# A change to a kernel

A Trainium2 kernel in raw Bass. Each change is traced through the code before it is run; then its result is given, and at the end why.

## The inputs

From the reference program:

~~~python
D_MODEL = 1024
BATCH = 1
SEQ = 256
DEPTH = 1
POOL_WINDOWS = (2, 4, 8, 16)
N_POOL_GROUPS = len(POOL_WINDOWS)
POOL_GROUP_DIM = D_MODEL // 8
POOL_WIDTH = N_POOL_GROUPS * POOL_GROUP_DIM
SSD_WIDTH = D_MODEL
SSD_HEAD_DIM = 64
SSD_HEADS = SSD_WIDTH // SSD_HEAD_DIM
SSD_GROUPS = 2
HEADS_PER_GROUP = SSD_HEADS // SSD_GROUPS
SSD_STATE = 128
SSD_CONV = 4
SSD_CHUNK = 128
CONV_DIM = SSD_WIDTH + 2 * SSD_GROUPS * SSD_STATE
MIX_WIDTH = POOL_WIDTH + SSD_WIDTH
IN_PROJ_DIM = POOL_WIDTH + SSD_WIDTH + CONV_DIM + SSD_HEADS
PEER_HEADS = 8
PEER_TOPK = 16
N_KEYS = 128
N_EXPERTS = N_KEYS * N_KEYS
D_KEY = 256
PEER_BLOCK = 128
N_MOD = 6
EPS = 1e-6
CHUNK = 64
LRU_WIDTH = D_MODEL
LRU_HEADS = 8
LRU_HEAD_DIM = LRU_WIDTH // LRU_HEADS
LRU_CONV = 4
LRU_C = 8.0
CONV_WIDTH = D_MODEL
CONV_GROUPS = 8
CONV_K = 3
N_BRANCHES = 2
IN_COLS = 2 * LRU_WIDTH + 3 * CONV_WIDTH + N_BRANCHES * D_MODEL
PEER_NKEYS = 128
PEER_N = PEER_NKEYS * PEER_NKEYS
PEER_DKEY = 256
def setup_inputs(seed=0):
    out = dict(first_inputs(seed))
    for name, value in second_inputs(seed + 1).items():
        if name != "x":
            out[name + "_2"] = value
    return out
def setup_inputs(seed=0):
    import zlib
    import numpy as np
    out = dict(_drawn_inputs(seed))
    spreads = {}
    factors = {'norm_mix': 2.856,
     'norm_ffn': 3.074,
     'pool_b': 3.633,
     'conv_b': 3.037,
     'ssd_norm': 3.465,
     'conv_a_b_2': 2.71,
     'b_a_2': 41.267,
     'b_x_2': 28.609,
     'final_g_2': 23.828,
     'd_skip': 19.202}
    for name, (base, spread) in spreads.items():
        noise = np.random.default_rng([zlib.crc32(name.encode()), seed]).standard_normal(out[name].shape)
        drawn = base * np.exp(spread * noise) if base else spread * noise
        out[name] = __import__('jax').numpy.asarray(drawn.astype(out[name].dtype))
    for name, factor in factors.items():
        out[name] = (out[name] * factor).astype(out[name].dtype)
    return out
~~~

## The kernel

This version passes the check below. Parts that the changes do not touch are left out, as marked.

~~~python
import numpy as np
import concourse.bass as bass
from concourse import mybir
from contextlib import ExitStack
P = 128
D = 1024
KC = D // P
T = 256
TT = T // P
POOL_W = (2, 4, 8, 16)
NPOOL = len(POOL_W)
SSD_TILES = 8
XBC_TILES = 12
HEADS = 16
HPG = 8
HD = 64
CH = 128
NCH = T // CH
TAPS = 4
TAPS_B = 3
PH = 8
LISTS = 2 * PH
TOPK = 16
NKEYS = 128
CROWN = 8
NCAND = CROWN * TOPK + CROWN
EPS = 1e-6
RING = 3
BLK = KC * P
LOWEST = -3.0e38
GATE_SCALE = 4096.0
_COLS = [("c", 8), ("b_ada", 48), ("norm_mix", 8), ("norm_ffn", 8), ("pool_b", 4), ("pool_scale", 4),
# ... lines 33 to 35 left out
COL = {}
# ... lines 37 to 40 left out
NCOL = _at
CIDENT, CONES, CMASK, CIOTA = 0, P, 2 * P, 3 * P
NCONST = 4 * P
def decoder_kernel(nc, A, out):
# ... lines 45 to 49 left out
    ALU = mybir.AluOpType
    ACT = mybir.ActivationFunctionType
    AX = mybir.AxisListType
    ds = bass.ds
    ctx = ExitStack()
    with ctx:
        def sb(name, shape, dt=fp32):
            return ctx.enter_context(nc.sbuf_tensor(name, shape, dt))
        sems = {}
        def S(name):
            if name not in sems:
                sems[name] = ctx.enter_context(nc.semaphore(name))
            return sems[name]
        NORMS = ["mix", "ssd", "ffn0"]
        HALVED = ["mix"]
        NORMED = ["mix2", "ffn1"]
        SPLITS = ["mix2", "ffn1"]
        HC = KC // 2
        def normed(eng, tag, halves=2):
            eng.wait_ge(S("norm_done"), 2 * NORMED.index(tag) + halves)
        def split_ready(eng, tag, halves=2):
            eng.wait_ge(S("h_split"), 2 * SPLITS.index(tag) + halves)
        xT = sb("xT", [P, KC, T])
        h_hi = sb("h_hi", [P, KC, T], fp32r)
# ... lines 74 to 88 left out
        cact = sb("cact", [P, 8])
        epsc = sb("epsc", [P, 1])
# ... lines 91 to 96 left out
        ps_all = ctx.enter_context(nc.psum_tensor("ps", [P, 8, 512], fp32))
        PS = [ps_all[:, i, :] for i in range(8)]
        def xs_hi(c, n=1):
            return (w_hi, w_lo)[c // HC][:, :, :].rearrange("p a b -> p (a b)")[:, c % HC * T:(c % HC + n) * T]
# ... lines 101 to 104 left out
        def col(name, i, n=1):
            a = COL[name][0] + i
            return prm[:, a:a + n]
        def region(at, *shape):
            n = int(np.prod(shape))
            v = arena[:, at:at + n]
            if len(shape) == 2:
                return v.rearrange("p (a b) -> p a b", b=shape[1])
            if len(shape) == 3:
                return v.rearrange("p (a b c) -> p a b c", b=shape[1], c=shape[2])
            return v
        ADA_DVE = (2, 3, 4, 5)
        ada_direct = region(0, 2, KC, D)
        ADA_AT = {2: (12288, 24640), 3: (12288, 24640), 4: (0, 8192), 5: (20544, 12288)}
        ADA_BANK = 7
        ADA_COLS = 64
        def ada_chunks(s, c, n=1):
            return region(ADA_AT[s][c // 4] + c % 4 * D, n * D)
        ada_acc = region(16384, 2, D)
# ... lines 124 to 130 left out
        rstd = region(32356, T)
        w_dt = region(32612, KC, HEADS)
        zeros = region(29796, T).bitcast(bf16)
        shift_sums = region(16384, KC, P)
# ... lines 135 to 167 left out
        G = arena[:, :].rearrange("p (i t) -> p i t", t=T)
# ... lines 169 to 196 left out
        ROW_BANKS = (0, 1, 6, 7)
        blocks = []
        def add(label, src, width=BLK, split=None):
            blocks.append((label, src, width, split))
        first = {}
        def mark(label):
            first[label] = len(blocks)
        TOP = 38
        GPP = 3
        def gate_turns(p):
            left = T // 4 - GPP * (p - TOP)
            return (min(2, max(0, left)), min(1, max(0, left - 2)))
# ... lines 209 to 211 left out
        for j in [*range(12 + KC, 24), *range(0, 12)]:
            add("w_in", A["w_in"][j], split="dve")
        def w_in_block(i):
            return first["w_in"] + i
        def first_tile(t):
            return PS[t // 2][:, (t % 2) * T:(t % 2 + 1) * T]
        def in_bank(i):
            return 4 + (i - KC) if i < KC + 3 else i % 3
        def mod_column(c, shift):
            at = (c // 2 * 2 + shift) * ADA_COLS
            return PS[6 + c % 2][:, at:at + ADA_COLS]
        mark("w_out")
        W_OUT = [*[("pool", i) for i in range(KC // 2)], *[("ssd", m) for m in range(KC)]]
        POOL_BANK = (4, 5, 0, 1)
        SSD_BANK = (2, 3, 4, 5, 0, 1, 2, 3)
        for kind, i in W_OUT:
            add("w_out", A[f"w_out_{kind}"][i])
        def w_out_block(kind, i):
            return first["w_out"] + W_OUT.index((kind, i))
        PAIRS = NKEYS // 2
        NBACK = PAIRS - 2
        def peer_blocks(l):
            mark(f"wq{l}")
            for j in range(LISTS):
                add("wq", A[f"wq{l}"][j], split="dve")
            mark(f"keys{l}")
            for j in range(2):
                add("keys", A[f"keys{l}"][:, j * BLK:(j + 1) * BLK])
            mark(f"exp{l}")
            for i in range(4 * PAIRS):
                add("exp", None, split="dve")
        peer_blocks(0)
        mark("w_in2")
        SECT = 7
# ... lines 246 to 256 left out
        def down_block_no(l, p):
            return first[f"exp{l}"] + 2 * p
        def up_block_no(l, j):
            return first[f"exp{l}"] + 2 * PAIRS + 2 * j
        def pair_at(j):
            return (j - 2) % PAIRS
        def more(at):
            return at[0] * at[1] if at else 0
        def more_in(at):
            return at[0] * (16 * at[1] // RING) if at else 0
        def more_low(at):
            return at[0] * (at[1] // RING) if at else 0
        def more_pairs(at):
            return 6 * at[0] if at else 0
# ... lines 271 to 275 left out
        def slot(n):
            return n % RING
        def x_tok(tt):
            return ring[:, slot(up_block_no(1, PAIRS) - 3 + tt), :]
        def part_slot(n):
            return split_no[n] % RING
        def last_split(n):
            before = [m for m in range(n) if blocks[m][3]]
            return before[-RING] if len(before) >= RING else None
        def wait_parts(eng, n, at=None):
            eng.wait_ge(S(f"low{part_slot(n)}"), more_low(at) + (split_no[n] // RING + 1))
        def wait_slot(eng, n):
            m = n - RING
            if m >= 0:
                if blocks[m][3]:
                    wait_parts(eng, m)
                else:
                    eng.wait_ge(S("block_used"), m + 1)
        def make_high(act, m, at=None):
            act.wait_ge(S(f"block_in{slot(m)}"), more_in(at) + 16 * (m // RING + 1))
            if at:
                act.wait_ge(S("block_used"), more(at) + (m - RING + 1))
            elif last_split(m) is not None:
                act.wait_ge(S("block_used"), last_split(m) + 1)
            nc.scalar.activation(ring_hi[:, part_slot(m), :], ring[:, slot(m), :],
                                 ACT.Copy).then_inc(S("high"), 1)
        def make_low(eng, ns, n, at=None):
            eng.wait_ge(S("high"), more(at) + (split_no[n] + 1))
            ns.tensor_tensor(ring_lo[:, part_slot(n), :], ring[:, slot(n), :],
                             ring_hi[:, part_slot(n), :].bitcast(fp32), ALU.subtract)\
                .then_inc(S(f"low{part_slot(n)}"), 1)
        def full(eng, n):
            eng.wait_ge(S(f"block_in{slot(n)}"), 16 * (n // RING + 1))
        block = ctx.enter_context(nc.Block())
        @block.sync
        def _(sp):
            def ada_load(s, k):
                i = ADA_DVE.index(s)
                sp.dma_start(ada_chunks(s, 2 * k, 2), A["w_ada"][s][:, 2 * k * D:2 * (k + 1) * D])\
                    .then_inc(S(f"ada_in{i % 2}_{k}"), 16)
            def ada_direct_load(c):
                for s in range(2):
                    sp.dma_start(ada_direct[:, s, c, :], A[f"w_ada{s}"][:, c * D:(c + 1) * D])\
                        .then_inc(S(f"ada_in{c % 2}_{c // 2}"), 16)
            def load(n, src, width):
                wait_slot(sp, n)
                sp.dma_start(ring[:, slot(n), 0:width], src).then_inc(S(f"block_in{slot(n)}"), 16)
            def experts(l):
                def table_load(name, i2, m, at=None):
                    if at:
                        wait_parts(sp, m - RING, at)
                        src = A[f"{name}{l}"][ds(i2, 1), :, :].rearrange("a p n -> (a p) n")
                    else:
                        wait_slot(sp, m)
                        src = A[f"{name}{l}"][i2]
                    sp.dma_start(ring[:, slot(m), :], src).then_inc(S(f"block_in{slot(m)}"), 16)
                def down_loads(p, at=None):
                    for k in range(2):
                        table_load("down", more(at) + (2 * p + k), down_block_no(l, p) + k, at)
                def up_loads(j, at=None):
                    for k in range(2):
                        table_load("up", more(at) + (2 * pair_at(j) + k), up_block_no(l, j) + k, at)
                def z_load(i, at=None):
                    if i >= 3:
                        sp.wait_ge(S(f"wf_ready{l}"), more_pairs(at) + i)
                    src = A[f"z{l}"][ds(more_pairs(at) + i, 1), :, :].rearrange("a p n -> (a p) n") if at \
                        else A[f"z{l}"][i]
                    sp.dma_start(z_back[i % 3], src).then_inc(S(f"z_in{l}_{i % 3}"), 16)
# ... lines 344 to 389 left out
            while n < len(blocks):
# ... lines 391 to 395 left out
                else:
# ... lines 397 to 420 left out
                    if label == "w_out" and b == 2:
                        sp.wait_ge(S("ada_acc"), KC)
                        for k in range(4):
                            ada_load(3, k)
# ... lines 425 to 430 left out
                    if first["wq0"] < n <= first["wq0"] + 4:
                        if n == first["wq0"] + 1:
                            sp.wait_ge(S("w_out_evac"), KC)
                            sp.wait_ge(S("ada_acc"), KC + 1)
                        ada_load(5, n - first["wq0"] - 1)
                    n += 1
# ... lines 437 to 443 left out
        def _(pe):
            mm = nc.tensor.matmul
            def norm_sum(tag, bank=4):
                for c in range(KC):
                    if c % HC == 0:
                        pe.wait_ge(S("sq_ready"), 2 * HALVED.index(tag) + c // HC + 1)
                    last = mm(PS[bank][:, 0:T], ones, sq[:, c, :], start=(c == 0), stop=(c == KC - 1))
                last.then_inc(S("sumsq"), 1)
            def ada(s):
                i = ADA_DVE.index(s)
                pe.wait_ge(S("ada_acc"), KC + i)
                pe.wait_ge(S("mod_ready"), KC + i)
                for j in range(KC):
                    last = mm(PS[ADA_BANK][:, j * ADA_COLS:(j + 1) * ADA_COLS],
                              ada_acc[:, i % 2, j * P:(j + 1) * P], ones[:, 0:ADA_COLS], start=True, stop=True)
                last.then_inc(S("ada_ps"), 1)
            def product(psum, stat, move, start, stop):
                (s_hi, s_lo), (m_hi, m_lo) = stat, move
                mm(psum, s_lo, m_hi, start=start, stop=False)
                mm(psum, s_hi, m_lo, start=False, stop=False)
                return mm(psum, s_hi, m_hi, start=False, stop=stop)
            def parts(n, a, b):
                return ring_hi[:, part_slot(n), a:b], ring_lo[:, part_slot(n), a:b]
            def split_linear(n, psum, at=None, tag=None, scaled=False, chunk_sem=None, chunk_base=0, half_done=None):
                wait_parts(pe, n, at)
                for c in range(KC):
                    if tag and c % HC == 0:
                        split_ready(pe, tag, c // HC + 1)
                    if chunk_sem:
                        pe.wait_ge(S(chunk_sem), chunk_base + c + 1)
                    move = (xs_hi(c), xs_lo[:, c, :]) if scaled else (h_hi[:, c, :], h_lo[:, c, :])
                    last = product(psum, parts(n, c * P, (c + 1) * P), move, c == 0, c == KC - 1)
                    if half_done and c == HC - 1:
                        last.then_inc(S(half_done), 1)
                last.then_inc(S("block_used"), 1)
            def split_pair(n, banks, chunk_sem, chunk_base=0):
                for k in range(2):
                    wait_parts(pe, n + k)
                for c in range(KC):
                    pe.wait_ge(S(chunk_sem), chunk_base + c + 1)
                    for k in range(2):
                        last = product(PS[banks[k]][:, 0:T], parts(n + k, c * P, (c + 1) * P),
                                       (h_hi[:, c, :], h_lo[:, c, :]), c == 0, c == KC - 1)
                        if c == KC - 1:
                            last.then_inc(S("block_used"), 1)
            def linear(n, psum, src):
                full(pe, n)
                for c in range(KC):
                    last = mm(psum, ring[:, slot(n), c * P:(c + 1) * P], src[:, c, :],
                              start=(c == 0), stop=(c == KC - 1))
                last.then_inc(S("block_used"), 1)
            def keep_warm(bank, count):
                for _ in range(count):
                    mm(PS[bank][:, 0:P], ident, ones, start=True, stop=True)
            def ada_column(s, c):
                pe.wait_ge(S(f"ada_in{c % 2}_{c // 2}"), 32)
                for k in range(KC):
                    last = mm(mod_column(c, 1 - s), ada_direct[:, s, c, k * P:(k + 1) * P],
                              cact[:, k:k + 1].to_broadcast([P, ADA_COLS]), start=(k == 0), stop=(k == KC - 1))
                return last
            def shift_column(c):
                pe.wait_ge(S("ada_acc"), c)
                mm(mod_column(c, 1), shift_sums[:, c, :], ones[:, 0:ADA_COLS], start=True, stop=True)\
                    .then_inc(S("ada_ps"), 1)
            def first_products(c):
                n = w_in_block(c)
                wait_parts(pe, n)
                pe.wait_ge(S("part_split"), c + 1)
                for t in range(KC):
                    last = product(first_tile(t), parts(n, t * P, (t + 1) * P), (h_hi[:, c, :], h_lo[:, c, :]),
                                   False, c == KC - 1 and t % 2 == 1)
                    if c == KC - 1 and t % 2 == 1 and t < KC - 1:
                        last.then_inc(S("first_done"), 1)
                last.then_inc(S("block_used"), 1)
            pe.wait_ge(S("zeros_ready"), 1)
            for b in range(4):
                mm(PS[b][:, :], zeros[:, 0:P], zeros[:, :], start=True, stop=False)
            for _ in range(12):
                mm(PS[5][:, :], zeros[:, 0:P], zeros[:, :], start=True, stop=True)
            pe.wait_ge(S("cst_in"), 16)
            norm_sum("mix")
            pe.wait_ge(S("cact_ready"), 1)
            ada_column(1, 0)
            ada_column(0, 0).then_inc(S("ada_ps"), 1)
            ada_column(1, 1)
            for c in range(KC):
                first_products(c)
                if c == 0:
                    shift_column(1)
                if c + 2 < KC:
                    ada_column(1, c + 2)
                    shift_column(c + 2)
            pe.wait_ge(S("w_dt_in"), 16)
            pe.wait_ge(S("part_made"), KC)
            pe.wait_ge(S("mod_ready"), KC)
            for c in range(KC):
                last = mm(PS[7][0:HEADS, 0:T], w_dt[:, c, :], hT[:, c, :], start=(c == 0), stop=(c == KC - 1))
            last.then_inc(S("dt_ps"), 1)
            def in_product(i):
                if i == KC + 3:
                    pe.wait_ge(S("w_in_evac"), KC - 2)
                elif i > KC + 3:
                    pe.wait_ge(S("w_in_evac"), i - 2)
                split_linear(w_in_block(i), PS[in_bank(i)][:, 0:T])
            for i in range(KC, XBC_TILES + 7):
                in_product(i)
            pe.wait_ge(S("pool_in"), 32)
            for tt in range(TT):
                for g in range(NPOOL):
                    last = mm(PS[3 + tt][:, g * P:(g + 1) * P], u[:, g, tt * P:(tt + 1) * P],
                              pool_w[:, g * P:(g + 1) * P], start=True, stop=True)
            last.then_inc(S("pooled_ps"), 1)
            in_product(XBC_TILES + 7)
            pe.wait_ge(S("acs_ready"), 1)
            pe.wait_ge(S("dte_ready"), 1)
            for i, (row, c) in enumerate([(2, 0), (2, 1), (4, 0), (4, 1), (5, 0)]):
# ... lines 560 to 589 left out
            def head_rows(h):
                if h >= len(ROW_BANKS):
                    pe.wait_ge(S("dec_ready"), h - len(ROW_BANKS) + 1)
                bank = PS[ROW_BANKS[h % 4]]
                pick_head = ident[:, h:h + 1].to_broadcast([P, P])
                mm(bank[:, 0:T], pick_head, dts[:, 4, :], start=True, stop=False)
                for c in range(NCH):
                    mm(bank[:, c * CH:(c + 1) * CH], ident16[:, :], mask16[:, :], start=False, stop=(c == NCH - 1))
                mm(bank[:, T:T + CH], pick_head, dts[:, 4, CH:], start=True, stop=True).then_inc(S("rows_ps"), 1)
# ... lines 599 to 645 left out
            for c in range(KC):
                pe.wait_ge(S("chunk_sq"), c + 1)
                last = mm(PS[6][:, 0:T], ones, sq[:, c, :], start=(c == 0), stop=(c == KC - 1))
                if c == KC - 1:
                    last.then_inc(S("sumsq"), 1)
                pe.wait_ge(S("y_scaled"), c + 1)
                if c == 0:
# ... lines 653 to 657 left out
            def x_square_sum(c):
                pe.wait_ge(S("chunk_sq"), KC + c + 1)
                if c == 0:
                    pe.wait_ge(S("rms"), NORMS.index("ssd") + 1)
                last = mm(PS[6][:, 0:T], ones, sq[:, c, :], start=(c == 0), stop=(c == KC - 1))
                if c == KC - 1:
                    last.then_inc(S("sumsq"), 1)
            for m in range(1, KC):
                if m == 1:
# ... lines 667 to 680 left out
            def row_of(bank, col, tt, q):
                return mm(PS[bank][:, col:col + P], roots[:, tt, q:q + 1].to_broadcast([P, P]), ident,
                          start=True, stop=True)
            def square_sum(c, tt, rhs, bank):
                return mm(PS[bank][:, 0:rhs.shape[-1]], sq2[:, c, tt * P:(tt + 1) * P], rhs,
                          start=(c == 0), stop=(c == KC - 1))
# ... lines 687 to 733 left out
                def down_block(m, p, k, at=None):
                    split_linear(m + k, PS[4 + p % 2][:, k * T:(k + 1) * T], at)
                def down_pair(p, at=None, turns=(0, 0)):
                    if p >= 2:
                        pe.wait_ge(S(f"act_done{l}"), more_pairs(at) + (p - 1))
                    for k in range(2):
                        for i in range(turns[k]):
                            gates(GPP * (p - TOP) + k * turns[0] + i, 2 * GPP * 3 * at[0] if at else 0)
                        down_block(down_block_no(l, p), p, k, at)
                def gates(g, extra=0):
                    half = g % 2
                    pe.wait_ge(S(f"onehot{l}"), extra + (g + 1))
                    if g >= 2:
                        pe.wait_ge(S(f"g_evac{l}"), extra + (g - 1))
                    for k in range(4):
                        for part in range(2):
                            last = mm(PS[half][:, k * P:(k + 1) * P],
                                      onehot[half][:, 0, k, :, :].rearrange("p a b -> p (a b)"),
                                      weighed[half][:, part, k, :, :].rearrange("p a b -> p (a b)"),
                                      start=(part == 0), stop=(part == 1))
                    last.then_inc(S(f"g_ps{l}"), 1)
# ... lines 755 to 847 left out
                    pe.wait_ge(S("w_out2_evac"), m - 3)
                split_linear(first["w_out2"] + m, PS[m % 4][:, 0:T], chunk_sem="merged_split" if m == 0 else None)
                if m >= 1:
                    pe.wait_ge(S("squares"), 2 + m)
                    for tt in range(TT):
                        square_sum(m - 1, tt, ones[:, 0:1], 4 + tt)
            peer(1)
        @block.scalar
        def _(act):
            A_ = nc.scalar.activation
            def split_h(tag, src):
                for f in range(2):
                    normed(act, tag, f + 1)
                    A_(h_hi[:, f * HC:(f + 1) * HC, :], src[:, f * HC:(f + 1) * HC, :], ACT.Copy)\
                        .then_inc(S("h_high"), 1)
            def highs(n, count, evac):
                for j in range(count):
                    if j + RING < count:
                        make_high(act, n + j + RING)
                    evac(j)
            act.wait_ge(S("prm_in"), 16)
            A_(cact[:, :], col("c", 0, 8), ACT.Silu).then_inc(S("cact_ready"), 1)
            act.wait_ge(S("eps_ready"), 1)
            for f in range(2):
                act.wait_ge(S(f"x_in{f}"), 16)
                A_(sq[:, f * HC:(f + 1) * HC, :], xT[:, f * HC:(f + 1) * HC, :], ACT.Square)\
                    .then_inc(S("sq_ready"), 1)
            act.wait_ge(S("sumsq"), NORMS.index("mix") + 1)
            A_(rstd, PS[4][:, 0:T], ACT.Sqrt, bias=epsc[:, 0:1], scale=1.0 / D).then_inc(S("rms"), 1)
            act.wait_ge(S("pads_ready"), 1)
            make_high(act, w_in_block(0))
            def shift_terms(c):
                act.wait_ge(S(f"ada_in{c % 2}_{c // 2}"), 32)
                for k in range(HC):
                    terms = ada_direct[:, 0, c, k * P:(k + 1) * P]
                    last = A_(terms, terms, ACT.Copy, scale=cact[:, k:k + 1])
                last.then_inc(S("shift_terms"), 1)
            shift_terms(1)
            for c in range(KC):
                act.wait_ge(S("mod_ready"), c + 1)
                act.wait_ge(S("x_scaled"), c + 1)
                scale, shift = mod[:, KC + c:KC + c + 1], mod[:, c:c + 1]
                A_(h_hi[:, c, :], sq[:, c, :], ACT.Identity, scale=scale, bias=shift).then_inc(S("part_high"), 1)
                A_(hT[:, c, :], sq[:, c, :], ACT.Identity, scale=scale, bias=shift).then_inc(S("part_made"), 1)
                if c + 2 < KC:
                    shift_terms(c + 2)
                if c == 0:
                    make_high(act, w_in_block(1))
                make_high(act, w_in_block(c + 2))
            def evac_in(i):
                if i < KC - 2:
                    act.wait_ge(S("first_done"), i // 2 + 1)
                elif i == KC - 2:
                    act.wait_ge(S("block_used"), w_in_block(KC))
                else:
                    act.wait_ge(S("block_used"), w_in_block(i) + 1)
                src = first_tile(i) if i < KC else PS[in_bank(i)][:, 0:T]
                if i < 12:
                    A_(xbc[:, i, :], src, ACT.Identity, bias=col("conv_b", i),
                       scale=col("conv_w", (TAPS - 1) * XBC_TILES + i))
                    A_(xbc_in[:, i, TAPS - 1:], src, ACT.Copy).then_inc(S("w_in_evac"), 1)
                elif i < 16:
                    A_(u[:, i - 12, :], src, ACT.Copy).then_inc(S("w_in_evac"), 1)
                else:
                    A_(zs[:, i - 16, :], src, ACT.Silu).then_inc(S("w_in_evac"), 1)
                if i == 8:
                    act.wait_ge(S("dt_ps"), 1)
                    A_(dts[0:HEADS, 0, :], PS[7][0:HEADS, 0:T], ACT.Identity,
                       bias=prm[0:HEADS, COL["dt_bias"][0]:COL["dt_bias"][0] + 1]).then_inc(S("dt_evac"), 1)
                    act.wait_ge(S("dt_evac"), 1)
                    A_(dts[0:HEADS, 1, :], dts[0:HEADS, 0, :], ACT.Abs).then_inc(S("abs_done"), 1)
                    A_(lru_s[:, 1, :], col("lam", 0, 8), ACT.Abs).then_inc(S("abs_done"), 1)
                    act.wait_ge(S("abs_done"), 1)
                    A_(dts[0:HEADS, 1, :], dts[0:HEADS, 1, :], ACT.Exp, scale=-1.0).then_inc(S("exp_done"), 1)
                    A_(lru_s[0:HEADS, 0, 0:1], prm[0:HEADS, COL["a_log"][0]:COL["a_log"][0] + 1], ACT.Exp)\
                        .then_inc(S("exp_done"), 1)
                    act.wait_ge(S("abs_done"), 2)
                    A_(lru_s[:, 1, :], lru_s[:, 1, :], ACT.Exp, scale=-1.0).then_inc(S("exp_done"), 1)
                if i == 10:
                    act.wait_ge(S("one_plus"), 1)
# ... lines 928 to 933 left out
                if i == 15:
                    act.wait_ge(S("acs_ready"), 1)
                    A_(dts[0:HEADS, 5, 0:CH], dts[0:HEADS, 4, 0:CH], ACT.Exp, scale=-1.0,
                       bias=dts[0:HEADS, 4, CH - 1:CH]).then_inc(S("dte_ready"), 1)
                if i == 18:
                    act.wait_ge(S("pooled_ps"), 1)
# ... lines 940 to 963 left out
            def gated(j):
                act.wait_ge(S("y_gated"), j + 1)
                A_(sq[:, j, :], mixT[:, NPOOL + j, :], ACT.Square).then_inc(S("chunk_sq"), 1)
                A_(zs[:, j, :], mixT[:, NPOOL + j, :], ACT.Copy, scale=col("ssd_norm", j)).then_inc(S("y_scaled"), 1)
            for h in range(HEADS):
                act.wait_ge(S("rows_ps"), h + 1)
# ... lines 970 to 981 left out
            gated(KC - 1)
            act.wait_ge(S("sumsq"), NORMS.index("ssd") + 1)
            A_(rstd, PS[6][:, 0:T], ACT.Sqrt, bias=epsc[:, 0:1], scale=1.0 / D).then_inc(S("rms"), 1)
            def peer(l, x_sem):
                gelu = ACT.Gelu if l == 0 else ACT.Gelu_apprx_tanh
                if l == 0:
# ... lines 988 to 992 left out
                    make_high(act, first["wq0"] + 1)
                    act.wait_ge(S("sumsq"), NORMS.index("ffn0") + 1)
                    A_(rstd, PS[6][:, 0:T], ACT.Sqrt, bias=epsc[:, 0:1], scale=1.0 / D).then_inc(S("rms"), 1)
                    act.wait_ge(S("mod_ready"), KC + 3)
                    for c in range(KC):
# ... lines 998 to 1002 left out
                def evac_q(j):
# ... lines 1004 to 1006 left out
                    elif j == 1:
                        act.wait_ge(S("root_ms"), 2)
                        A_(roots[:, :, 0:1], roots[:, :, 0:1], ACT.Sqrt).then_inc(S("root_ready"), 1)
                    elif j == 2:
                        act.wait_ge(S("row_ps"), 2)
                        A_(rstd, PS[6][:, 0:T], ACT.Copy).then_inc(S("rows_ready"), 1)
                    elif j == 6:
                        split_h("ffn1", hT[:, :, :])
# ... lines 1015 to 1047 left out
                def gates(g, extra=0):
                    act.wait_ge(S(f"g_ps{l}"), extra + (g + 1))
                    t0 = extra * 4 + g * 4
                    dst = G[:, :, t0:t0 + 4] if isinstance(extra, int) else G[:, :, ds(t0, 4)]
                    A_(dst, PS[g % 2][:, :].rearrange("p (t i) -> p i t", t=4), ACT.Copy)\
                        .then_inc(S(f"g_evac{l}"), 1)
# ... lines 1054 to 1070 left out
                def weights_high(p, at=None, used=None):
                    act.wait_ge(S(f"wf_ready{l}"), more_pairs(at) + (p + 1))
                    if used is not None:
                        act.wait_ge(S("block_used"), more(at) + used)
                    A_(w_hi[:, p % 2, :], wf[:, p % 2, :], ACT.Copy).then_inc(S(f"w_high{l}"), 1)
                def up_pair(j, at=None):
                    m = up_block_no(l, j)
                    weights_high(j + 1, at, used=m)
                    make_high(act, m + RING, at)
                    if j < PAIRS - 2:
                        make_high(act, m + RING + 1, at)
# ... lines 1082 to 1116 left out
            for c in range(KC):
                if c % HC == 0:
                    act.wait_ge(S("x_peer0"), c // HC + 1)
                A_(xs_hi(c), xT[:, c, :], ACT.Copy, scale=gain[:, c:c + 1]).then_inc(S("xs_high"), 1)
            for f in range(2):
                A_(sq2[:, f * HC:(f + 1) * HC, :], xT[:, f * HC:(f + 1) * HC, :], ACT.Square, scale=D ** -0.5)\
                    .then_inc(S("squares"), 1)
            make_high(act, first["w_in2"] + 2)
            act.wait_ge(S("root_ms"), 1)
            A_(roots[:, :, :], roots[:, :, :], ACT.Sqrt).then_inc(S("root_ready"), 1)
            make_high(act, first["w_in2"] + 3)
            act.wait_ge(S("row_ps"), 1)
            A_(rows2, PS[6][:, :].rearrange("p (q t) -> p q t", q=2), ACT.Copy).then_inc(S("rows_ready"), 1)
            make_high(act, first["w_in2"] + 4)
            def w_in2_block(s):
                return first["w_in2"] + s if s < NIN2 else first["w_out2"] + s - NIN2
            for s in range(2, NIN2):
# ... lines 1134 to 1170 left out
                if ROOT0 <= s < ROOT0 + 2:
                    act.wait_ge(S("mult_sq"), 1)
                    half = slice((s - ROOT0) * HC, (s - ROOT0 + 1) * HC)
                    A_(th[:, half, :], th[:, half, :], ACT.Sqrt).then_inc(S("mult_ready"), 1)
            act.wait_ge(S("merged"), KC - 1)
            A_(h_hi[:, HC:KC - 1, :], gg[:, HC:KC - 1, :], ACT.Copy).then_inc(S("merged_high"), KC - 1 - HC)
# ... lines 1177 to 1179 left out
            for m in range(KC):
# ... lines 1181 to 1184 left out
                act.wait_ge(S("w_out2_evac"), m + 1)
                A_(xs_hi(m), xT[:, m, :], ACT.Copy, scale=col("norm2", m)).then_inc(S("xs_high"), 1)
                A_(sq2[:, m, :], xT[:, m, :], ACT.Square, scale=D ** -0.5).then_inc(S("squares"), 1)
            peer(1, "w_out2_evac")
        @block.vector
        def _(dve):
            v = nc.vector
            counts = {"mod_ready": KC, "ada_acc": KC - 1}
            def link(ins, signal="dve_chain", by=1):
                counts[signal] = counts.get(signal, 0) + by
                ins.then_inc(S(signal), by)
                dve.wait_ge(S(signal), counts[signal])
            TTn, TS, STT = v.tensor_tensor, v.tensor_scalar, v.scalar_tensor_tensor
            def norm_dve(tag, src, dst, scale, shift=None):
                dve.wait_ge(S("rms"), NORMS.index(tag) + 1)
                link(v.reciprocal(rstd, rstd))
                for f in range(2):
                    half = range(f * HC, (f + 1) * HC)
                    for c in half:
                        last = STT(dst[:, c, :], src[:, c, :], scale(c), rstd, ALU.mult, ALU.mult)
                    if shift is not None:
                        link(last)
                        for c in half:
                            last = TS(dst[:, c, :], dst[:, c, :], shift(c), None, ALU.add)
                    link(last, "norm_done")
            def split_low(tag, src):
                for f in range(2):
                    half = slice(f * HC, (f + 1) * HC)
                    dve.wait_ge(S("h_high"), 2 * SPLITS.index(tag) + f + 1)
                    link(TTn(h_lo[:, half, :], src[:, half, :], h_hi[:, half, :].bitcast(fp32), ALU.subtract),
                         "h_split")
            def ada_chunk(s, c):
                i = ADA_DVE.index(s)
                if c == 0 and i >= 2:
                    dve.wait_ge(S("ada_ps"), KC + i - 1)
                if c % 2 == 0:
                    dve.wait_ge(S(f"ada_in{i % 2}_{c // 2}"), 32 + 16 * (i // 2 + 1))
                acc = ada_acc[:, i % 2, :]
                if c == 0:
                    link(TS(acc, ada_chunks(s, c), cact[:, c:c + 1], None, ALU.mult))
                else:
                    link(STT(acc, ada_chunks(s, c), cact[:, c:c + 1], acc, ALU.mult, ALU.add),
                         "ada_acc" if c == KC - 1 else "dve_chain")
            def ada_out(s):
                dve.wait_ge(S("ada_ps"), KC + ADA_DVE.index(s) + 1)
                m = mod[:, s * KC:(s + 1) * KC]
                link(TTn(m, PS[ADA_BANK][:, ::ADA_COLS], col("b_ada", s * KC, KC), ALU.add), "mod_ready")
                if s == 4:
                    link(STT(m, m, 1.0, col("norm_ffn", 0, KC), ALU.add, ALU.mult))
            link(v.memset(zeros, 0.0), "zeros_ready")
            link(v.memset(epsc[:, :], EPS), "eps_ready")
            v.memset(eps2[:, 0:1], EPS)
            v.memset(eps2[:, 1:2], EPS * EPS)
            v.memset(sums_of[:, :, 0:1], 1.0)
            link(v.memset(xbc_in[:, :, 0:TAPS - 1], 0.0), "pads_ready")
            dve.wait_ge(S("prm_in"), 16)
            final_gain = col("norm_final", 0, KC)
            TTn(gain[:, :], final_gain, col("norm1", 0, KC), ALU.mult)
            link(TTn(sums_of[:, :, 1], final_gain, final_gain, ALU.mult))
            link(TS(sums_of[:, :, 1], sums_of[:, :, 1], EPS, None, ALU.add))
            dve.wait_ge(S("cact_ready"), 1)
            dve.wait_ge(S("cst_in"), 16)
            v.tensor_copy(ident16[:, :], ident)
            v.tensor_copy(mask16[:, :], mask)
            v.tensor_copy(iota16[:, :, :].rearrange("p a b -> p (a b)"), iota)
            link(v.memset(dts[:, 4, :], 0.0))
            scale_bias = col("b_ada", KC, KC)
            link(TS(scale_bias, scale_bias, 1.0, None, ALU.add))
            def low_in(i):
                make_low(dve, v, w_in_block(i))
            dve.wait_ge(S("rms"), 1)
            link(v.reciprocal(rstd, rstd))
            def shift_terms(c):
                dve.wait_ge(S(f"ada_in{c % 2}_{c // 2}"), 32)
                terms = ada_direct[:, 0, c, HC * P:].rearrange("p (k n) -> p k n", n=P)
                link(TTn(terms, terms, cact[:, HC:, None].to_broadcast([P, HC, P]), ALU.mult))
            def shift_sum(c):
                dve.wait_ge(S("shift_terms"), c)
                v.tensor_reduce(shift_sums[:, c, :], ada_direct[:, 0, c, :].rearrange("p (k n) -> p n k", n=P),
                                AX.X, ALU.add).then_inc(S("ada_acc"), 1)
            def scaled_x(c):
                TTn(sq[:, c, :], xT[:, c, :], rstd, ALU.mult).then_inc(S("x_scaled"), 1)
            def mod_columns(c):
                dve.wait_ge(S("ada_ps"), c + 1)
                STT(mod[:, KC + c:KC + c + 1], mod_column(c, 0)[:, 0:1], scale_bias[:, c:c + 1],
                    col("norm_mix", c), ALU.add, ALU.mult)
                TTn(mod[:, c:c + 1], mod_column(c, 1)[:, 0:1], col("b_ada", c), ALU.add).then_inc(S("mod_ready"), 1)
            def h_low(c):
                dve.wait_ge(S("part_high"), c + 1)
                dve.wait_ge(S("part_made"), c + 1)
                TTn(h_lo[:, c, :], hT[:, c, :], h_hi[:, c, :].bitcast(fp32), ALU.subtract)\
                    .then_inc(S("part_split"), 1)
            scaled_x(0)
            mod_columns(0)
            low_in(0)
            h_low(0)
            shift_terms(1)
            shift_sum(1)
            low_in(1)
            shift_terms(2)
            scaled_x(1)
            shift_sum(2)
            for c in range(1, KC):
                mod_columns(c)
                if 2 < c + 1 < KC:
                    shift_sum(c + 1)
                h_low(c)
                low_in(c + 1)
                if c + 2 < KC:
                    shift_terms(c + 2)
                if c + 1 < KC:
                    scaled_x(c + 1)
            low_in(KC + 1)
            def conv_tile(j):
                dve.wait_ge(S("w_in_evac"), j + 1)
                for k in range(TAPS - 1):
                    link(STT(xbc[:, j, :], xbc_in[:, j, k:k + T], col("conv_w", k * XBC_TILES + j), xbc[:, j, :],
                             ALU.mult, ALU.add), "conv_ready" if (j, k) == (XBC_TILES - 1, TAPS - 2) else "dve_chain")
            def softplus_u(e, u, exps):
                dve.wait_ge(S("exp_done"), exps)
                link(TS(u, e, 1.0, None, ALU.add), "one_plus")
            def log1p(e, u, ln, tmp, steps=range(7)):
                if 0 in steps:
                    link(TS(u, u, -1.0, None, ALU.add))
                    link(TS(tmp, u, 0.0, None, ALU.is_equal))
                    link(TTn(u, u, tmp, ALU.add))
                    link(v.reciprocal(u, u))
                if 6 in steps:
                    link(TTn(u, u, ln, ALU.mult))
                    link(TTn(u, u, tmp, ALU.add))
                    link(TTn(ln, u, e, ALU.mult))
            H16 = slice(0, HEADS)
# ... lines 1317 to 1361 left out
            def y_pair(j):
                dve.wait_ge(S("y_ps"), 2 * j + 2)
                for par in range(2):
                    rows = slice(par * HD, (par + 1) * HD)
                    skip = prm[rows, COL["d_skip"][0] + j:COL["d_skip"][0] + j + 1]
                    last = STT(mixT[rows, NPOOL + j, :], xbc[rows, j, :], skip,
                               PS[2 + j % 2][rows, par * T:(par + 1) * T], ALU.mult, ALU.add)
                last.then_inc(S("y_evac"), 1)
                dve.wait_ge(S("y_evac"), j + 1)
                TTn(mixT[:, NPOOL + j, :], mixT[:, NPOOL + j, :], zs[:, j, :], ALU.mult).then_inc(S("y_gated"), 1)
# ... lines 1372 to 1397 left out
            for c in range(5):
                ada_chunk(3, c)
            dve.wait_ge(S("rms"), NORMS.index("ssd") + 1)
            link(v.reciprocal(rstd, rstd))
            dve.wait_ge(S("pool_evac"), KC)
# ... lines 1403 to 1415 left out
            LOW_EVERY = 1.45
# ... lines 1417 to 1437 left out
                def scaled(tt):
                    dve.wait_ge(S("root_ready"), tt + 3)
                    link(v.reciprocal(roots[:, tt, 0:1], roots[:, tt, 0:1]))
                    for f in range(2):
                        half = slice(f * 512, (f + 1) * 512)
                        STT(x_tok(tt)[:, half], x_tok(tt)[:, half], roots[:, tt, 0:1], final_row[:, half],
                            ALU.mult, ALU.mult).then_inc(S("scaled_out"), 1)
# ... lines 1445 to 1460 left out
            def ffn0_low(c):
                dve.wait_ge(S("part_high"), KC + c + 1)
                STT(h_lo[:, c, :], hT[:, c, :], mod[:, 3 * KC + c:3 * KC + c + 1], h_hi[:, c, :].bitcast(fp32),
                    ALU.add, ALU.subtract).then_inc(S("part_split"), 1)
            def peer(l, scale, shift):
                wq = first[f"wq{l}"]
                if l == 0:
                    make_low(dve, v, wq + 1)
                    dve.wait_ge(S("rms"), NORMS.index("ffn0") + 1)
                    link(v.reciprocal(rstd, rstd))
                    for c in range(KC):
                        STT(hT[:, c, :], xT[:, c, :], scale(c), rstd, ALU.mult, ALU.mult).then_inc(S("part_made"), 1)
                        if c >= 2:
                            ffn0_low(c - 2)
# ... lines 1475 to 1482 left out
                else:
# ... lines 1484 to 1492 left out
                    for j in range(LISTS):
                        dve.wait_ge(S("block_used"), wq + j + 1)
                        TTn(qT[:, j, :], PS[j % 4][:, 0:T], rstd, ALU.mult).then_inc(S("q_evac1"), 1)
                        if j + RING + 1 < LISTS:
                            make_low(dve, v, wq + j + RING + 1)
# ... lines 1498 to 1506 left out
                def low(n):
                    make_low(dve, v, n)
                def lows_to(count):
                    nonlocal lows
                    assert lows <= count
                    while lows < count:
                        low(down_block_no(l, 0) + lows)
                        lows += 1
                def pace(us):
                    nonlocal spent
                    spent += us
                    if spent >= LOW_EVERY:
                        spent -= LOW_EVERY
                        lows_to(lows + 1)
# ... lines 1521 to 1586 left out
                def onehots(g):
                    if g >= 2:
                        dve.wait_ge(S(f"g_ps{l}"), g - 1)
                    TTn(onehot[g % 2].rearrange("p s t a b -> p (s t) a b"),
                        iota16[:, None, :, :].to_broadcast([P, 8, HD, 2]),
                        sel16[:, g, 0, :, :, :].rearrange("p s t b -> p (s t) b")[:, :, None, :]
                        .to_broadcast([P, 8, HD, 2]), ALU.is_equal).then_inc(S(f"picked{l}"), 1)
                def weights_in(g):
                    dve.wait_ge(S(f"picked{l}"), g + 1)
                    for part in range(2):
                        last = TTn(weighed[g % 2][:, part, :, :, :], onehot[g % 2][:, 1, :, :, :],
                                   sel16[:, g, 1, part, :, :][:, :, None, :].to_broadcast([P, 4, HD, 2]), ALU.mult)
                    last.then_inc(S(f"onehot{l}"), 1)
# ... lines 1600 to 1611 left out
                def weigh(j, src, at=None):
                    i2 = 2 * more_pairs(at) + 2 * pair_at(j)
                    g2 = G[:, ds(i2, 2), :] if at else G[:, i2:i2 + 2, :]
                    TTn(wf[:, j % 2, :].rearrange("p (i t) -> p i t", i=2),
                        src.rearrange("p (i t) -> p i t", i=2), g2, ALU.mult).then_inc(S(f"wf_ready{l}"), 1)
                def weigh_kept(j):
                    dve.wait_ge(S(f"act_done{l}"), NBACK + j + 1)
                    weigh(j, wf[:, j % 2, :])
                def weigh_back(j, at=None):
                    in_loop = 32 * at[0] if at else 0
                    dve.wait_ge(S(f"z_in{l}_{(j - 2) % 3}"), in_loop + 16 * ((j - 2) // 3 + 1))
                    weigh(j, z_back[(j - 2) % 3], at)
                def weights_low(p, at=None):
                    dve.wait_ge(S(f"w_high{l}"), more_pairs(at) + (p + 1))
                    TTn(w_lo[:, p % 2, :], wf[:, p % 2, :], w_hi[:, p % 2, :].bitcast(fp32), ALU.subtract)\
                        .then_inc(S(f"w_ready{l}"), 1)
                def up_pair(j, at=None):
                    m = up_block_no(l, j)
                    if j == 0:
                        weigh_kept(1)
                    else:
                        weigh_back(j + 1, at)
                    weights_low(j + 1, at)
                    make_low(dve, v, m + RING, at)
                    if j < PAIRS - 2:
                        make_low(dve, v, m + RING + 1, at)
# ... lines 1638 to 1665 left out
            def lows2(s):
                nonlocal next_low
                while next_low <= s:
                    n = first["w_in2"] + next_low if next_low < NIN2 else first["w_out2"] + next_low - NIN2
                    make_low(dve, v, n)
                    next_low += 1
# ... lines 1672 to 1686 left out
            dve.wait_ge(S("rows_ready"), 1)
            def conv_chunk(dst, src, name, bias, taps, j, signal="dve_chain"):
                if bias:
                    link(TS(dst[:, j, :], src[:, j, 0:T], col(name, j), col(bias, j), ALU.mult, ALU.add))
                else:
                    link(TS(dst[:, j, :], src[:, j, 0:T], col(name, j), None, ALU.mult))
                for k in range(1, taps):
                    link(STT(dst[:, j, :], src[:, j, k:k + T], col(name, k * KC + j), dst[:, j, :],
                             ALU.mult, ALU.add), signal if k == taps - 1 else "dve_chain")
            def evacuated(s):
                lows2(min(s + RING, NIN2 + KC - 1))
                dve.wait_ge(S("in2_evac"), s - KC + 1)
            def used(s):
                dve.wait_ge(S("block_used"), first["w_in2"] + s + 1)
                lows2(min(s + RING, NIN2 + KC - 1))
# ... lines 1702 to 1781 left out
            def merge(j):
                if j < KC - 1:
                    evacuated(6 * KC + j)
                else:
                    dve.wait_ge(S("in2_evac"), NIN2 - KC)
                link(TTn(gg[:, j, :], gg[:, j, :], hs[:, j, :], ALU.mult))
                link(TTn(gg[:, j, :], gg[:, j, :], yb[:, j, :], ALU.add), "merged")
            def merged_low(a, b):
                dve.wait_ge(S("merged_high"), HC if b <= HC else b)
                TTn(h_lo[:, a:b, :], gg[:, a:b, :], h_hi[:, a:b, :].bitcast(fp32), ALU.subtract)\
                    .then_inc(S("merged_split"), b - a)
# ... lines 1793 to 1812 left out
def _chunks(w, n):
    k, m = w.shape
    return np.ascontiguousarray(w.reshape(k // P, P, m // n, n).transpose(2, 1, 0, 3)).reshape(m // n, P, -1)
def _columns(v):
    return np.ascontiguousarray(v.reshape(-1, P).T)
def kernel(**inputs):
    import concourse.bacc as bacc
    from concourse.bass_utils import run_bass_kernel_spmd
    I = {k: np.asarray(v) for k, v in inputs.items()}
# ... lines 1822 to 1849 left out
    def down(t):
        return np.ascontiguousarray(t.reshape(NKEYS, NKEYS, KC, P).transpose(1, 3, 2, 0)).reshape(NKEYS, P, D)
    def up(t):
        return np.ascontiguousarray(t.reshape(NKEYS, NKEYS, D).transpose(1, 0, 2))
    def keys(k):
        return np.ascontiguousarray(k.reshape(LISTS, NKEYS, P).transpose(2, 0, 1)).reshape(P, LISTS * NKEYS)
    def heads(a, x):
        w = np.stack([a, x], axis=1).reshape(2, 4, 2, P, P)
        return np.ascontiguousarray(w.transpose(0, 3, 1, 2, 4)).reshape(2, P, BLK)
    arrays = {
        "prm": np.concatenate([prm[n] for n, _ in _COLS], axis=1),
        "cst": cst, "band": band, "final_row": np.tile(I["final_g_2"][None, :], (P, 1)),
# ... lines 1862 to 1881 left out
    for name, a in arrays.items():
        a = np.ascontiguousarray(a)
        feed[f"in_{name}"] = a
        A[name] = nc.dram_tensor(f"in_{name}", a.shape, mybir.dt.from_np(a.dtype), kind="ExternalInput").ap()
    out = nc.dram_tensor("out", (P, TT, D), mybir.dt.float32, kind="ExternalOutput").ap()
    for name, shape in (("z0", (NKEYS // 2, P, 512)), ("z1", (NKEYS // 2, P, 512)), ("x_spill", (P, KC, T))):
        A[name] = nc.dram_tensor(f"kept_{name}", shape, mybir.dt.float32, kind="Internal").ap()
# ... lines 1889 to 1893 left out
~~~

## The check

Each version is built for the chip and then run in the instruction-level simulator with its race detector on. The run must end, and the outputs must be finite and agree with the reference within bounds. A version can fail by a data race, a semaphore race, a deadlock, NaN or inf, wrong values, a read of memory that it has not written, or a refusal by the build. The simulator fills memory that was never written with NaN and refuses most reads of bytes that still belong to an earlier tile.

## Change 1, to the kernel above

~~~diff
--- before.py
+++ after.py
@@ -502,7 +502,7 @@
                               cact[:, k:k + 1].to_broadcast([P, ADA_COLS]), start=(k == 0), stop=(k == KC - 1))
                 return last
             def shift_column(c):
-                pe.wait_ge(S("ada_acc"), c)
+                pe.wait_ge(S("ada_acc"), max(1, c))
                 mm(mod_column(c, 1), shift_sums[:, c, :], ones[:, 0:ADA_COLS], start=True, stop=True)\
                     .then_inc(S("ada_ps"), 1)
             def first_products(c):
@@ -524,12 +524,11 @@
             norm_sum("mix")
             pe.wait_ge(S("cact_ready"), 1)
             ada_column(1, 0)
-            ada_column(0, 0).then_inc(S("ada_ps"), 1)
+            shift_column(0)
             ada_column(1, 1)
+            ada_column(0, 1).then_inc(S("ada_ps"), 1)
             for c in range(KC):
                 first_products(c)
-                if c == 0:
-                    shift_column(1)
                 if c + 2 < KC:
                     ada_column(1, c + 2)
                     shift_column(c + 2)
@@ -872,17 +871,17 @@
                 act.wait_ge(S(f"x_in{f}"), 16)
                 A_(sq[:, f * HC:(f + 1) * HC, :], xT[:, f * HC:(f + 1) * HC, :], ACT.Square)\
                     .then_inc(S("sq_ready"), 1)
-            act.wait_ge(S("sumsq"), NORMS.index("mix") + 1)
-            A_(rstd, PS[4][:, 0:T], ACT.Sqrt, bias=epsc[:, 0:1], scale=1.0 / D).then_inc(S("rms"), 1)
-            act.wait_ge(S("pads_ready"), 1)
-            make_high(act, w_in_block(0))
             def shift_terms(c):
                 act.wait_ge(S(f"ada_in{c % 2}_{c // 2}"), 32)
                 for k in range(HC):
                     terms = ada_direct[:, 0, c, k * P:(k + 1) * P]
                     last = A_(terms, terms, ACT.Copy, scale=cact[:, k:k + 1])
                 last.then_inc(S("shift_terms"), 1)
-            shift_terms(1)
+            shift_terms(0)
+            act.wait_ge(S("sumsq"), NORMS.index("mix") + 1)
+            A_(rstd, PS[4][:, 0:T], ACT.Sqrt, bias=epsc[:, 0:1], scale=1.0 / D).then_inc(S("rms"), 1)
+            act.wait_ge(S("pads_ready"), 1)
+            make_high(act, w_in_block(0))
             for c in range(KC):
                 act.wait_ge(S("mod_ready"), c + 1)
                 act.wait_ge(S("x_scaled"), c + 1)
@@ -1252,16 +1251,16 @@
             link(TS(scale_bias, scale_bias, 1.0, None, ALU.add))
             def low_in(i):
                 make_low(dve, v, w_in_block(i))
-            dve.wait_ge(S("rms"), 1)
-            link(v.reciprocal(rstd, rstd))
             def shift_terms(c):
                 dve.wait_ge(S(f"ada_in{c % 2}_{c // 2}"), 32)
                 terms = ada_direct[:, 0, c, HC * P:].rearrange("p (k n) -> p k n", n=P)
                 link(TTn(terms, terms, cact[:, HC:, None].to_broadcast([P, HC, P]), ALU.mult))
             def shift_sum(c):
-                dve.wait_ge(S("shift_terms"), c)
-                v.tensor_reduce(shift_sums[:, c, :], ada_direct[:, 0, c, :].rearrange("p (k n) -> p n k", n=P),
-                                AX.X, ALU.add).then_inc(S("ada_acc"), 1)
+                dve.wait_ge(S("shift_terms"), max(1, c))
+                terms = ada_direct[:, 0, c, :]
+                for width in (4 * P, 2 * P):
+                    link(TTn(terms[:, 0:width], terms[:, 0:width], terms[:, width:2 * width], ALU.add))
+                TTn(shift_sums[:, c, :], terms[:, 0:P], terms[:, P:2 * P], ALU.add).then_inc(S("ada_acc"), 1)
             def scaled_x(c):
                 TTn(sq[:, c, :], xT[:, c, :], rstd, ALU.mult).then_inc(S("x_scaled"), 1)
             def mod_columns(c):
@@ -1274,19 +1273,26 @@
                 dve.wait_ge(S("part_made"), c + 1)
                 TTn(h_lo[:, c, :], hT[:, c, :], h_hi[:, c, :].bitcast(fp32), ALU.subtract)\
                     .then_inc(S("part_split"), 1)
+            shift_terms(0)
+            shift_sum(0)
+            dve.wait_ge(S("rms"), 1)
+            link(v.reciprocal(rstd, rstd))
             scaled_x(0)
             mod_columns(0)
             low_in(0)
             h_low(0)
-            shift_terms(1)
-            shift_sum(1)
+            scaled_x(1)
+            mod_columns(1)
+            shift_terms(2)
+            shift_sum(2)
             low_in(1)
-            shift_terms(2)
-            scaled_x(1)
-            shift_sum(2)
-            for c in range(1, KC):
+            h_low(1)
+            low_in(2)
+            shift_terms(3)
+            scaled_x(2)
+            for c in range(2, KC):
                 mod_columns(c)
-                if 2 < c + 1 < KC:
+                if c + 1 < KC:
                     shift_sum(c + 1)
                 h_low(c)
                 low_in(c + 1)
~~~

### Trace

1. Hunks in order.
- `shift_column`: the wait on `ada_acc` becomes `max(1, c)`.
- PE prologue: `shift_column(0)` replaces `ada_column(0, 0)`. `ada_column(0, 1)` moves ahead of the loop with the `ada_ps` increment, and `shift_column(1)` is removed. Banks 6 and 7.
- ACT: `shift_terms(0)` is placed before the `sumsq` wait, and `shift_terms(1)` after `make_high` is removed. It touches `ada_direct[:, 0, 0]`, `cact` and semaphore `shift_terms`.
- DVE `shift_sum`: a tree of adds replaces `tensor_reduce`, with wait `max(1, c)`.
- DVE prologue: column 0 is summed before `rms`, column 1 is handled without a sum, and the loop starts at 2.

2. Count of `ada_acc`. DVE calls `shift_sum(0)`, `shift_sum(2)`, then `shift_sum(3)` to `shift_sum(7)` from loop trips c=2..6, giving values 1, 2, 3..7. `counts = {"mod_ready": KC, "ada_acc": KC - 1}` still begins at 7. PE waits 1 for column 0 and c for columns 2..7, so value c means columns 0, 2..c are summed. The counts agree.

3. Count of `ada_ps`. `shift_column(0)` gives 1, `ada_column(0, 1)` gives 2, and `shift_column(2)` to `shift_column(7)` give 3..8. `mod_columns(c)` waits `c + 1`, and `ada_column(1, c)` precedes each increment on PE. The total of 8 is what `KC + i` later assumes.

4. Count of `shift_terms`. ACT gives 1 for column 0, then columns 2..7 from trips c=0..5 give 2..7. DVE waits 1, 2, 3..7. Each sum waits for its own column.

5. Is `ada_direct[:, 0, 1]` still raw when `ada_column(0, 1)` reads it? Both calls `shift_terms(1)` are gone, and no printed line multiplies column 1. `ada_column(1, 0)` reads index s=1, which no terms step touches. The matmul against `cact` gives column 1's shift, so the values are right.

6. PSUM. `mod_column(0, *)` is bank 6 at columns 0 and 64; `mod_column(1, *)` is bank 7 at 0 and 64. While DVE reads bank 6 in `mod_columns(0)`, PE writes bank 7. PE returns to bank 6 at `ada_column(1, 2)`, after `first_products(0)`, whose `pe.wait_ge(S("part_split"), c + 1)` needs `h_low(0)`, later than `mod_columns(0)` on DVE. DVE reads bank 7 after `ada_ps` 2; PE's next bank 7 write is `ada_column(1, 3)`, after `part_split` 2. In the middle, `mod_columns(4)` in bank 6 is followed by a bank 6 write only after `first_products(4)`. No conflict. Each start clears bits and not data, and earlier groups in the bank are complete, as the Trainium skill's PSUM page describes.

7. The tree. ACT scales floats 0..511 and DVE 512..1023 of column c. `shift_sum` waits for the ACT half, and the DVE half is linked. Width 512 adds 512..1023 into 0..511, linked; width 256 adds 256..511 into 0..255, linked; the last add goes to `shift_sums[:, c, :]`. That is the sum of eight 128-wide blocks. Operands are SBUF, same partitions, and input and output overlap only exactly. `tensor_tensor` has no 2-port mode. Legal, and chained.

8. Deadlock? ACT trip 0 needs `mod_ready` 1 and `x_scaled` 1, both before `low_in(0)` on DVE. DVE `mod_columns(1)` needs `ada_ps` 2, issued by PE before `first_products(0)`. `shift_sum(2)` needs ACT's `shift_terms(2)`, in trip 0. `low_in(1)` and `low_in(2)` need `high` 2 and 3, also trip 0. `low_in(3)` needs `make_high` of block 3, which waits for block 0's use, satisfied by `first_products(0)`. The last trip is c=7: `mod_columns(7)`, `h_low(7)`, `low_in(8)`, then `low_in(9)`. `scaled_x` runs 0, 1, 2, 3..7. No cycle among printed lines. SP's order of `ada_direct_load` is left out.

9. `shift_sums` slot 0 (floats 16384..16511) is newly used. DVE writes it before PE reads it by `ada_acc` 1. Other users of those bytes in left-out region lines cannot be seen.

10. The moved ACT read. `A_(cact[:, :], col("c", 0, 8), ACT.Silu).then_inc(S("cact_ready"), 1)` writes `cact`. The new `shift_terms(0)` reads `scale=cact[:, k:k + 1]` on the same engine. Which wait on ACT lies between and proves that write complete? The ACT waits there are `eps_ready`, `x_in0`, `x_in1` and `ada_in0_0`. `eps_ready` comes from a DVE memset before `dve.wait_ge(S("cact_ready"), 1)`. The others are DMA completions. No printed line makes them depend on `cact_ready`.

11. Was it ordered before? `shift_terms(1)` stood after `act.wait_ge(S("sumsq"), ...)`. `sumsq` comes from PE after `sq_ready` 2, incremented by Squares that follow the Silu in ACT's FIFO queue. That order existed only through the round trip, and moving the read ahead of `sumsq` drops it.

12. Do the two intervening Squares close it? They carry increments that ACT does not wait on. The Trainium skill's VectorE page reports that a same-engine read after a write without a semaphore can be stale, naming a ScalarE accumulator output used as the next op's `scale`; it adds that one intervening DVE op removed staleness there, so on the chip the values may well be right. A race detector that follows semaphores has no such edge. This kernel itself waits in the like case: `act.wait_ge(S("abs_done"), 2)` guards `lru_s[:, 1, :]`, although two Exp activations stand between its Abs and its reader. Likewise `dt_evac` is waited on by the engine that raised it.

13. Other readers of `cact`: PE waits on `cact_ready` before `ada_column(1, 0)`, and DVE waits on it before `shift_terms(0)`. Only ACT lacks the wait. `epsc` is guarded by `eps_ready`.

14. Weighing. Counts, banks, arithmetic and progress all hold. The one open place is ACT's first `shift_terms(0)`, reading `cact` with no wait on its own Silu, at the very start of the run and independent of schedule. The forecast is a data race on `cact`; the remaining doubt is whether the detector treats ACT's own queue, with the intervening Squares, as ordering.

Verdict before the run: it fails with a data race (chance of passing: 24 in 100).

### Result

The version failed with a data race.

~~~text
RaceCondition: Single-core race (core 0)
READ(cact) without proper synchronization with prior op WRITE(cact) which is Activation instruction #1, but this READ is only synchronized with Activation instructions through #0.
Prior Instruction I-10911 : ACT Activation wait:S[prm_in]>=16 out=[dt.float32@cact_set:[[8, 128], [1, 8]]] in=[dt.float32@prm_set:[[270, 128], [1, 8]], 0, 1, 0] func=ActivationFunctionType.Silu  update:S[cact_ready]++1
Current Instruction I-10918 : ACT Activation wait:S[ada_in0_0]>=32 out=[dt.float32@arena_set:[[32768, 128], [1, 128]]] in=[dt.float32@arena_set:[[32768, 128], [1, 128]], 0, dt.float32@cact_set:[[8, 128], [1, 1]], 0] func=ActivationFunctionType.Copy 
~~~

## Trying a fix

Step 10 found this fault. The WRITE is I-10911, the Silu with `S[cact_ready]++1`; the READ is I-10918, a Copy of `shift_terms(0)` held only by `S[ada_in0_0]>=32`, and ACT is synchronized only through #0. ACT's own wait on `cact_ready` repairs it.

~~~diff
--- before.py
+++ after.py
@@ -878,4 +878,5 @@
                     last = A_(terms, terms, ACT.Copy, scale=cact[:, k:k + 1])
                 last.then_inc(S("shift_terms"), 1)
+            act.wait_ge(S("cact_ready"), 1)
             shift_terms(0)
             act.wait_ge(S("sumsq"), NORMS.index("mix") + 1)
~~~

The wait proves the Silu complete before the first `scale=cact[:, k:k + 1]` read and covers ACT's later ones. Its single increment is already queued ahead on ACT and depends only on `prm_in`, so no cycle or count arises. The early move of `shift_terms(0)` stays. What remains is a fault hidden behind the first: the left-out load order on SP, or another user of `shift_sums` slot 0. Steps 2 to 8 hold, so a pass is likely. Chance of passing: 88 in 100.

The patched version passed the check.

The pass confirms that the wait closes the race on `cact`, though the patched version was not run on a chip. The patch cures the fault with one same-engine wait and keeps all of the change, including the early place of `shift_terms(0)`. The order it adds is the order that the read needs. Neither of the two risks left in the forecast showed. The printed lines show no other place to mend.

## Why change 1 failed

The rule comes from the message: issue order on ACT does not order an activation's read after an earlier activation's write; a wait or an explicit drain must. Before the change, step 11's round trip through `sumsq` gave that proof.

On the chip: the VectorE page reports a stale ScalarE accumulator output used as the next op's `scale`, but also that one intervening DVE op removes the staleness there. Here two Squares intervene on ScalarE, and the simulator run does not tell whether a chip would read `cact` stale.

The trace in hindsight. The forecast was right, and steps 10 and 11 decided it. The result settles step 14's doubt: the two Squares between do not order the pair for the detector. The counts of steps 2 to 4 recount correctly: `ada_acc` 1 to 7, `ada_ps` 1 to 8, `shift_terms` 1 to 7.

Step 1 is wrong in one word: `ada_column(0, 1)` does not move ahead of the loop, since the kernel before the change has no such call. The diff adds it, and only the `ada_ps` increment is taken over from `ada_column(0, 0)`. The verdict does not rest on that word. Step 9 passed over a printed user of the same bytes, `ada_acc = region(16384, 2, D)`. Steps 8 and 9 left SP's load order and any further users of the `shift_sums` bytes to unprinted lines; the patched version's pass shows no failure there in the simulator.

To carry over. When an instruction is moved ahead of a semaphore wait on its own engine, check whether that wait was the only proof that an earlier write of the same engine, here a per-partition `scale` operand, had completed.
